# Chunk-sum forming, spilling and tile reuse for the down projection, with the spill stores moved from SP to the Activation queue

A Trainium2 kernel in raw Bass, reviewed for correctness before it was run.

## The reference

~~~python
import jax, jax.numpy as jnp
from jax import lax
import numpy as np
D_MODEL = 1024
BATCH = 1
SEQ = 512
DEPTH = 1
EPS = 1e-6
SGU_CHUNK = 128
SGU_GROUPS = 8
SGU_WIDTH = D_MODEL
SGU_GROUP_DIM = SGU_WIDTH // SGU_GROUPS
GLA_HEADS = 4
GLA_DK = D_MODEL // 2
GLA_DV = D_MODEL
GLA_HEAD_DK = GLA_DK // GLA_HEADS
GLA_HEAD_DV = GLA_DV // GLA_HEADS
GLA_LOWRANK = 16
GLA_GATE_NORMALIZER = 16.0
GLA_CHUNK = 64
D_FF = -(-(8 * D_MODEL) // (3 * 256)) * 256
IN_SIZES = (SGU_WIDTH, SGU_WIDTH, GLA_DK, GLA_DK, GLA_DV, GLA_DV, GLA_LOWRANK, D_MODEL, D_MODEL)
IN_COLS = 2 * SGU_WIDTH + 2 * GLA_DK + 2 * GLA_DV + GLA_LOWRANK + 2 * D_MODEL
kernel_name = "hybrid_gmlp_gla_gated_merge"
def rms_norm(x, w):
    xf = x.astype(jnp.float32)
    y = xf * lax.rsqrt(jnp.mean(xf * xf, axis=-1, keepdims=True) + EPS)
    return (y * w.astype(jnp.float32)).astype(x.dtype)
def layer_norm(x, w, b):
    xf = x.astype(jnp.float32)
    mu = jnp.mean(xf, axis=-1, keepdims=True)
    var = jnp.mean(jnp.square(xf - mu), axis=-1, keepdims=True)
    y = (xf - mu) * lax.rsqrt(var + EPS)
    return (y * w.astype(jnp.float32) + b.astype(jnp.float32)).astype(x.dtype)
def chunked_sgu(u, v, ln_w, ln_b, w_s, b_s):
    B, S, _ = v.shape
    n = S // SGU_CHUNK
    v = layer_norm(v, ln_w, ln_b)
    vc = v.reshape(B, n, SGU_CHUNK, SGU_GROUPS, SGU_GROUP_DIM)
    mask = jnp.tril(jnp.ones((SGU_CHUNK, SGU_CHUNK), dtype=bool))
    w = jnp.where(mask[None], w_s, jnp.zeros_like(w_s)).astype(v.dtype)
    mixed = jnp.einsum('gts,bnsgc->bntgc', w, vc) + b_s.T.astype(v.dtype)[:, :, None]
    return u * mixed.reshape(B, S, SGU_WIDTH)
def gla(q, k, v, gk, r, norm_w):
    out_dtype = q.dtype
    B, S, _ = q.shape
    n = S // GLA_CHUNK
    def heads(t, d):
        return t.astype(jnp.float32).reshape(B, n, GLA_CHUNK, GLA_HEADS, d).transpose(0, 3, 1, 2, 4)
    qh = heads(q, GLA_HEAD_DK) * (GLA_HEAD_DK ** -0.5)
    kh = heads(k, GLA_HEAD_DK)
    vh = heads(v, GLA_HEAD_DV)
    g = heads(gk, GLA_HEAD_DK)
    b = jnp.cumsum(g, axis=3)
    b_last = b[:, :, :, -1:, :]
    q_dec = qh * jnp.exp(b)
    k_dec = kh * jnp.exp(-b)
    k_end = kh * jnp.exp(b_last - b)
    mask = jnp.tril(jnp.ones((GLA_CHUNK, GLA_CHUNK), dtype=bool))
    scores = jnp.einsum('bhntd,bhnsd->bhnts', q_dec, k_dec)
    scores = jnp.where(mask, scores, 0.0)
    o_intra = jnp.einsum('bhnts,bhnsv->bhntv', scores, vh)
    kv = jnp.einsum('bhnsd,bhnsv->bhndv', k_end, vh)
    decay = jnp.exp(b_last[:, :, :, 0, :])
    def step(state, inp):
        dec, kv_n = inp
        return dec[..., None] * state + kv_n, state
    s0 = jnp.zeros((B, GLA_HEADS, GLA_HEAD_DK, GLA_HEAD_DV), jnp.float32)
    _, s_prev = lax.scan(step, s0, (jnp.moveaxis(decay, 2, 0), jnp.moveaxis(kv, 2, 0)))
    s_prev = jnp.moveaxis(s_prev, 0, 2)
    o = o_intra + jnp.einsum('bhntd,bhndv->bhntv', q_dec, s_prev)
    o = o * lax.rsqrt(jnp.mean(o * o, axis=-1, keepdims=True) + EPS) * norm_w.astype(jnp.float32)
    o = o.transpose(0, 2, 3, 1, 4).reshape(B, S, GLA_DV)
    return (o * jax.nn.silu(r.astype(jnp.float32))).astype(out_dtype)
def setup_inputs(seed: int = 0) -> dict:
    key = jax.random.key(seed)
    ks = jax.random.split(key, 24)
    L = DEPTH
    nrm = jax.random.normal
    def dense(k, fan_in, fan_out):
        return nrm(k, (L, fan_in, fan_out), jnp.float32) * fan_in ** -0.5
    def gain(k, d):
        return 1.0 + 0.05 * nrm(k, (L, d), jnp.float32)
    return {
        "x": nrm(ks[0], (BATCH, SEQ, D_MODEL), jnp.float32),
        "norm1_w": gain(ks[1], D_MODEL),
        "w_in": dense(ks[2], D_MODEL, IN_COLS),
        "b_in": 0.02 * nrm(ks[3], (L, IN_COLS), jnp.float32),
        "sgu_ln_w": gain(ks[4], SGU_WIDTH),
        "sgu_ln_b": 0.02 * nrm(ks[5], (L, SGU_WIDTH), jnp.float32),
        "sgu_w": 0.5 * SGU_CHUNK ** -0.5 * nrm(ks[6], (L, SGU_GROUPS, SGU_CHUNK, SGU_CHUNK), jnp.float32),
        "sgu_b": 1.0 + 0.1 * nrm(ks[7], (L, SGU_GROUPS, SGU_CHUNK), jnp.float32),
        "w_gk2": dense(ks[8], GLA_LOWRANK, GLA_DK),
        "b_gk": 0.1 * nrm(ks[9], (L, GLA_DK), jnp.float32),
        "gla_norm_w": gain(ks[10], GLA_HEAD_DV),
        "w_branch_a": dense(ks[11], SGU_WIDTH, D_MODEL),
        "w_branch_b": dense(ks[12], GLA_DV, D_MODEL),
        "w_out": dense(ks[13], D_MODEL, D_MODEL),
        "norm2_w": gain(ks[14], D_MODEL),
        "w_ffn_gate": dense(ks[15], D_MODEL, D_FF),
        "w_ffn_up": dense(ks[16], D_MODEL, D_FF),
        "w_ffn_down": dense(ks[17], D_FF, D_MODEL),
        "final_norm_w": 1.0 + 0.05 * nrm(ks[18], (D_MODEL,), jnp.float32),
    }
def reference(x, norm1_w, w_in, b_in, sgu_ln_w, sgu_ln_b, sgu_w, sgu_b, w_gk2, b_gk,
              gla_norm_w, w_branch_a, w_branch_b, w_out, norm2_w, w_ffn_gate, w_ffn_up,
              w_ffn_down, final_norm_w):
    split_points = [int(s) for s in np.cumsum(IN_SIZES)[:-1]]
    h = x
    for l in range(DEPTH):
        xn = rms_norm(h, norm1_w[l])
        proj = xn @ w_in[l] + b_in[l]
        u, v, q, k, vg, r, g_lr, gate_a, gate_b = jnp.split(proj, split_points, axis=-1)
        ya = chunked_sgu(jax.nn.gelu(u), jax.nn.gelu(v), sgu_ln_w[l], sgu_ln_b[l], sgu_w[l], sgu_b[l])
        gk = jax.nn.log_sigmoid((g_lr @ w_gk2[l] + b_gk[l]).astype(jnp.float32)) / GLA_GATE_NORMALIZER
        yb = gla(q, k, vg, gk, r, gla_norm_w[l])
        merged = jax.nn.sigmoid(gate_a) * (ya @ w_branch_a[l]) + jax.nn.sigmoid(gate_b) * (yb @ w_branch_b[l])
        h = h + merged @ w_out[l]
        xn2 = rms_norm(h, norm2_w[l])
        h = h + (jax.nn.silu(xn2 @ w_ffn_gate[l]) * (xn2 @ w_ffn_up[l])) @ w_ffn_down[l]
    return rms_norm(h, final_norm_w)
_drawn_inputs = setup_inputs
def setup_inputs(seed=0):
    import zlib
    import numpy as np
    out = dict(_drawn_inputs(seed))
    spreads = {}
    factors = {'b_in': 3.514,
     'sgu_ln_w': 8.0,
     'sgu_ln_b': 38.011,
     'b_gk': 4.032,
     'gla_norm_w': 3.379,
     'sgu_b': 2.785,
     'norm2_w': 2.834}
    for name, (base, spread) in spreads.items():
        noise = np.random.default_rng([zlib.crc32(name.encode()), seed]).standard_normal(out[name].shape)
        drawn = base * np.exp(spread * noise) if base else spread * noise
        out[name] = __import__('jax').numpy.asarray(drawn.astype(out[name].dtype))
    for name, factor in factors.items():
        out[name] = (out[name] * factor).astype(out[name].dtype)
    return out
~~~

## The kernel before

This version passed the check below.

Parts that the change does not touch are left out, as marked.

~~~python
from contextlib import ExitStack
import numpy as np
import concourse.bass as bass
from concourse import mybir
ALU = mybir.AluOpType
ACT = mybir.ActivationFunctionType
F32 = mybir.dt.float32
F32R = mybir.dt.float32r
BF16 = mybir.dt.bfloat16
U8 = mybir.dt.uint8
P = 128
SEQ = 512
D = 1024
TT = SEQ // P
KD = D // P
HEADS = 4
DK = 128
DV = 256
CHUNK = 64
NCH = SEQ // CHUNK
GROUPS = 8
LOWRANK = 16
DFF = 2816
KF = DFF // P
EPS = 1e-6
GATE_NORM = 16.0
KV_BANKS = (2, 3, 5)
BLK = 2048
HALF = 512
C_U, C_V, C_Q, C_K, C_VG, C_R, C_LR, C_GA, C_GB = 0, 1024, 2048, 2560, 3072, 4096, 5120, 5136, 6160
B_VG = 0
B_QK = 8
B_RU = 12
B_MERGE = 20
B_OUT = B_MERGE + 2
B_FFN = B_OUT + 4
FFN_IT = DFF // 256
PAIRS = FFN_IT - 1
HT = SEQ // 2
DOWN_CHUNKS = 2
DOWN_PAIRS = 2 * DOWN_CHUNKS
K_PLAIN = KD * DOWN_CHUNKS
DOWN_BLKS = (KF - K_PLAIN) // 2
B_DOWN = B_FFN + 2
N_BLKS = B_DOWN + DOWN_BLKS
W_MERGE, W_OUT = 20, 36
GATE_PAIRS = 3
BRANCH_PAIRS = 4
MERGE_PAIRS = GATE_PAIRS + BRANCH_PAIRS
LAST_FFN = MERGE_PAIRS + PAIRS
LAST_PAIR = LAST_FFN + DOWN_PAIRS
SKIPPED_MERGE = 2 * MERGE_PAIRS
W_DOWN = B_DOWN + SKIPPED_MERGE + 2 * PAIRS
SKIPPED = SKIPPED_MERGE + 2 * PAIRS + 2 * DOWN_PAIRS
MERGE_LOADS = ((MERGE_PAIRS + 1) // 2 * 16, MERGE_PAIRS // 2 * 16)
N_FORMED, N_HIGH, N_LOW = 11, 12, 9
A_FORMED, A_HIGH, A_LOW, A_REFILL, A_STORED = N_FORMED + 4, N_HIGH + 4, N_LOW + 4, 6, 64
K_QK, K_LR, K_R, K_U, K_GA, K_GB, K_BGK, K_GN, K_N1, K_N2, K_END = 0, 8, 9, 17, 25, 33, 41, 45, 47, 55, 63
SUM_TILES = (20, 18, 16, 14), (20, 18, 20, 18)
SUMS_IN = (6, 6, 7, 7), (8, 9, 9, 9)
WARM_UP = 10
KB = 1024
BASE = 16512
def build(nc, x, x_t, wstream, w_lr, cols, vbias, lnw, lnb, sgub, sgu_wt, w_gk2, ident_d, causal_d, finalw, out):
    with ExitStack() as ctx:
        def sb(name, kb, shape, dtype=F32):
            return nc.alloc_sbuf_tensor_at(name, shape, dtype, offset=BASE + int(kb * KB))
        def sem(name):
            return ctx.enter_context(nc.semaphore(name))
        def at(p, k, o=0):
            i, c = p
            return c * k + o if i is None else i * (2 * k) + (c * k + o)
        raw = [sb(f"raw{s}", 8 * s, [P, BLK]) for s in range(2)]
        w_hi = [sb(f"w_hi{s}", 16 + 8 * s, [P, BLK], F32R) for s in range(2)]
# ... lines 75 to 111 left out
        rt = ([sb("rt_a0", 156, [P, 4, HT]), sb("rt_a1", 172, [P, 4, HT])],
              [sb("rt_b0", 112, [P, 4, HT]), sb("rt_b1", 116, [P, 4, HT])])
        act_sum = {k: sb(f"act_sum{k}", 112 + 2 * k, [P, 4, HT]) for k in sorted(set(SUM_TILES[0] + SUM_TILES[1]))}
        sum_raw = [sb(f"sum_raw{n}", 160 + 8 * n, [P, 4, HT]) for n in range(3)]
        sum_raw.append(sb("sum_raw3", 64, [P, KD, SEQ])[:, 0:4, HT:SEQ])
# ... lines 117 to 123 left out
        SLOT = {"A11": 181, "S1": 189, "A22": 189, "S2": 197, "S4": 197, "S3": 32, "A12": 40}
# ... lines 125 to 171 left out
        down_sums = nc.dram_tensor("down_sums", (4 * DOWN_CHUNKS, P, 4 * HT), F32).ap()
        turned_sums = nc.dram_tensor("turned_sums", (4, P, 4 * HT), F32).ap()
        acc = ctx.enter_context(nc.psum_tensor("acc", [P, 8, HALF], F32))
# ... lines 175 to 214 left out
        second_t3 = sem("second_t3")
        t_stored, t_loaded, first_t_low = sem("t_stored"), sem("t_loaded"), sem("first_t_low")
        refill_high, refill_low = sem("refill_high"), sem("refill_low")
        gates_taken, branch_taken = sem("gates_taken"), sem("branch_taken")
# ... lines 219 to 227 left out
        product_done, taken, joined = sem("product_done"), sem("taken"), sem("joined")
        silp_ready, pair_ready = sem("silp_ready"), sem("pair_ready")
        first_ms_ready = sem("first_ms_ready")
        h0_low = sem("h0_low")
# ... lines 232 to 236 left out
        block = ctx.enter_context(nc.Block())
        def act_quarters(m):
            a1, a2 = act[:, KD * m:KD * m + 4, :], act[:, KD * m + 4:KD * m + 8, :]
            return a1[:, :, 0:HT], a1[:, :, HT:SEQ], a2[:, :, 0:HT], a2[:, :, HT:SEQ]
# ... lines 241 to 247 left out
        def _(sp):
# ... lines 249 to 259 left out
            sp.wait_ge(block0_low, 2)
            with sp.Fori(1, B_OUT // 2) as i:
                for s in range(2):
                    sp.wait_ge(hi_ready, i * 2 + (s - 1))
# ... lines 264 to 271 left out
            def pair_read(p):
                sp.wait_ge(op_high, at(p, 7))
                sp.wait_ge(plain_low, at(p, 3))
                sp.wait_ge(s_formed, at(p, 4))
            sp.wait_ge(t_stored, 64)
            sp.wait_ge(staged, 2 * HEADS)
            for n in range(4):
# ... lines 279 to 301 left out
            pair_read((None, MERGE_PAIRS))
            for s in range(2):
                sp.dma_start(raw[s][:, :], wstream[W_OUT + 2 + s]).then_inc(raw_landed[s], 16)
            sp.wait_ge(product_done, 7 * MERGE_PAIRS)
            for s in range(2):
                sp.dma_start(raw_ffn[s][:, :], wstream[W_OUT + 4 + s]).then_inc(ffn_landed[s], 16)
            W_FFN = W_OUT + 4
            sp.wait_ge(hi_ready, B_FFN)
            sp.wait_ge(lo_ready, B_FFN)
            pair_weights(wstream[W_FFN + 2:W_FFN + 4], 0)
            sp.wait_ge(up_done, 2)
            pair_weights(wstream[W_FFN + 4:W_FFN + 6], 1)
            def sums_away(q, ns):
                for m in range(DOWN_CHUNKS):
                    for n in ns:
                        if SUMS_IN[m][n] == q:
                            sp.wait_ge(t_formed, A_FORMED + 4 * m + n + 1)
                            sp.dma_start(down_sums[4 * m + n], act_sum[SUM_TILES[m][n]][:, :, :].rearrange("p k t -> p (k t)")
                                         ).then_inc(t_stored, 16)
            def sum_back(p, n):
                m = (p - LAST_FFN) // 2
                dst = sum_raw[n][:, :, :].rearrange("p k t -> p (k t)") if n < 3 else sum_raw[n]
                src = down_sums[4 * m + n] if n < 3 else down_sums[4 * m + n].rearrange("p (k t) -> p k t", k=4)
                sp.wait_ge(t_stored, A_STORED + 64 * DOWN_CHUNKS)
                sp.wait_ge(product_done, 7 * p + (2, 3, 4, 6)[n] - 7)
                sp.dma_start(dst, src).then_inc(sum_landed[n], 16)
            for p in range(MERGE_PAIRS + 3, LAST_PAIR + 1):
                ends = p - 2 in (LAST_FFN, LAST_FFN + 2)
                sums_away(p - 2 - MERGE_PAIRS, range(3))
                if ends:
                    for n in range(3):
                        sum_back(p - 2, n)
                pair_read((None, p - 2))
                w = W_FFN + 2 * (p - MERGE_PAIRS) if p <= LAST_FFN else W_DOWN + 2 * (p - LAST_FFN - 1)
                pair_weights(wstream[w:w + 2], p % 2)
                sums_away(p - 2 - MERGE_PAIRS, (3,))
                if ends:
                    sum_back(p - 2, 3)
            pair_read((None, LAST_PAIR - 1))
            for s in range(2):
                sp.dma_start(raw[s][:, :], wstream[B_DOWN + SKIPPED + s]).then_inc(raw_landed[s], 16)
            sp.wait_ge(hi_ready, N_BLKS - 2)
            sp.wait_ge(lo_ready, N_BLKS - 2)
            sp.dma_start(raw[0][:, :], wstream[N_BLKS + SKIPPED - 1]).then_inc(raw_landed[0], 16)
            for t in range(TT - 1):
                sp.wait_ge(vector_scaled, t + 1 if t < 2 else 4)
                sp.wait_ge(pool_scaled, min(t + 1, 2))
                sp.dma_start(out[t * P:(t + 1) * P, :], h[:, t, :]).then_inc(y_stored, 16)
# ... lines 350 to 358 left out
        def _(pool):
# ... lines 360 to 368 left out
            pool.affine_select(out=swt[:, :, :], in_=swt[:, :, :], compare_op=ALU.is_ge, fill=0.0, base=0,
                               pattern=[[0, GROUPS], [1, P]], channel_multiplier=-1).then_inc(swt_masked, 1)
            with pool.Fori(1, B_OUT // 2) as i:
                for s in range(2):
                    low(i * 2 + s, s, i * 16 + 16)
# ... lines 374 to 421 left out
            def gated_pair(p):
                q = (p[0], p[1] - MERGE_PAIRS)
                pool.wait_ge(silp_ready, at(q, 1))
                pool.tensor_tensor(act[:, bass.ds(at(q, 2), 2), :].rearrange("p a (h t) -> p (a h) t", h=2),
                                   silp[:, :, :], cq[:, :, 1, :], ALU.mult).then_inc(pair_ready, 1)
            def act_x(n, m, ks, ts):
                pool.wait_ge(refill_high, A_REFILL + n)
                k = KD * m + ks.start
                pool.tensor_tensor(xt_lo[:, ks, ts], act[:, k:k + 4, ts], xt_hi[:, ks, ts], ALU.subtract).then_inc(refill_low, 1)
            def add_pair(p):
# ... lines 432 to 434 left out
                for i in range(2):
                    c0 = n * HALF + i * HT
                    quarter = h[:, :, c0:c0 + HT]
                    pool.tensor_tensor(quarter, quarter, cq[:, 2 * i:2 * i + 2, :, :].rearrange("p j t c -> p (j t) c"),
                                       ALU.add).then_inc(h_added, 1)
            def pair(p, c, first=False):
                a12_low(c, at(p, 7, (5 if first else 4) - 7))
                if p[0] is None and p[1] == LAST_FFN:
                    act_x(1, 0, slice(0, 4), slice(0, HT))
                if not first:
                    gated_pair((p[0], p[1] - 1))
                a22_low(c, at(p, 7, 6 - 7))
                a11_low(1 - c, at(p, 7, 1))
            def down_pair(p):
                c, m = p % 2, (p - LAST_FFN - 1) // 2
                a12_low(c, 7 * p - 3)
                if p in (LAST_FFN + 1, LAST_FFN + 3):
                    act_x(3 * m + 2, m, slice(4, 8), slice(0, HT))
                elif p < LAST_PAIR:
                    act_x(3 * m + 4, m + 1, slice(0, 4), slice(0, HT))
                if p == LAST_FFN + 1:
                    gated_pair((None, LAST_FFN))
                else:
                    add_pair(p - 1)
                a22_low(c, 7 * p - 1)
                if p in (LAST_FFN + 1, LAST_FFN + 3):
                    act_x(3 * m + 3, m, slice(4, 8), slice(HT, SEQ))
                if p < LAST_PAIR:
                    a11_low(1 - c, 7 * p + 1)
            a11_low(0, 1)
            for p in range(1, MERGE_PAIRS + 1):
                merge_pair(p)
            def low_out(s):
                pool.wait_ge(hi_ready, B_OUT + s + 1)
# ... lines 469 to 475 left out
            def ffn_low(s):
                pool.wait_ge(hi_ready, B_FFN + s + 1)
                pool.tensor_tensor(w_lo[s][:, :], raw_ffn[s][:, :], w_hi[s][:, :], ALU.subtract).then_inc(lo_ready, 1)
            ffn_low(0)
            for hf in range(2):
                pool.wait_ge(xt_hi_ready, 4 + hf + 1)
                pool.tensor_tensor(xt_lo[:, 4 * hf:4 * hf + 4, 0:P], hx[:, 4 * hf:4 * hf + 4, 0:P],
                                   xt_hi[:, 4 * hf:4 * hf + 4, 0:P], ALU.subtract).then_inc(h0_low, 1)
            ffn_low(1)
            pool.wait_ge(lo_ready, B_DOWN)
            a11_low(0, 7 * MERGE_PAIRS + 1)
            pair((None, MERGE_PAIRS + 1), 0, first=True)
            with pool.Fori(1, (SUMS_IN[0][0] - 1) // 2 + 1) as i:
                for c in (1, 0):
                    pair((i, MERGE_PAIRS + 1 - c), c)
            for p in range(MERGE_PAIRS + SUMS_IN[0][0], LAST_FFN + 1):
                for m in range(DOWN_CHUNKS):
                    if 2 * (p - 1 - MERGE_PAIRS) in SUM_TILES[m]:
                        pool.wait_ge(t_stored, A_STORED + 64 * (m + 1))
                pair((None, p), p % 2)
            for p in range(LAST_FFN + 1, LAST_PAIR + 1):
                down_pair(p)
            pool.wait_ge(product_done, 7 * LAST_PAIR - 3)
            low(B_DOWN, 0, 8 * B_DOWN)
            add_pair(LAST_PAIR)
            low(B_DOWN + 1, 1, 8 * B_DOWN)
            low(N_BLKS - 1, 0, 16 * (N_BLKS // 2))
            pool.wait_ge(fw_landed, 16)
            for t in range(2):
                pool.wait_ge(acc_free, 32 + 2 * t + 2)
                pool.tensor_tensor(weighed_h[:, t, :], h[:, t, HALF:D], fw[:, HALF:D], ALU.mult).then_inc(right_weighed, 1)
# ... lines 507 to 512 left out
        def _(a):
# ... lines 514 to 580 left out
            def store_sum(n):
                a.wait_ge(t_formed, n + 1)
                a.dma_start(turned_sums[n], tx[n][:, :, :].rearrange("p k t -> p (k t)")).then_inc(t_stored, 16)
            for j in range(3):
                high2(6 + j, j % 2, block_used, 3 + j + 1)
# ... lines 586 to 596 left out
            def queries_or_keys(i):
                for j in range(2):
# ... lines 599 to 603 left out
                    high2(i * 2 + (B_QK + 2 + j), j, tile_done, i * 4 + (2 * j + 2))
                    if i == 0 and j == 0:
                        norm_root()
            queries_or_keys(0)
# ... lines 608 to 618 left out
            queries_or_keys(1)
            a.wait_ge(t_stored, 64)
            with a.Fori(0, HEADS) as i:
                def silu_r(t):
                    a.wait_ge(tile_done, i * 4 + (8 + t + 1))
# ... lines 624 to 716 left out
            def refill_t(p, n, src):
                a.wait_ge(product_done, 7 * p + (2, 3, 4, 6)[n] - 7)
                if p == 5 and n == 2:
                    a.wait_ge(second_t3, 1)
                else:
                    a.wait_ge(t_formed, 4 + 4 * ((p - 3) // 2) + (2 if p == 5 and n == 3 else n) + 1)
                a.activation(mt_hi[n][:, :, :] if n < 3 else xt_hi[:, 0:4, HT:SEQ], src, ACT.Copy).then_inc(t_high, 1)
            def merged_high(u):
# ... lines 725 to 732 left out
            def merge_pair(p):
                c = (p - 1) % 2
                n, nn = (p + 1) // 2 * 16, (p + 2) // 2 * 16
                ends = p in (3, 5)
                if ends:
# ... lines 738 to 754 left out
                if p < MERGE_PAIRS:
                    a.wait_ge(s_low, 3 if p == 1 else 4 * p - 3)
                    a21_copy(1 - c, nn)
                    a11_high(1 - c, nn)
                else:
                    a.wait_ge(plain_low, 3 * p - 3)
# ... lines 761 to 772 left out
                if p < MERGE_PAIRS:
                    a.wait_ge(product_done, 7 * p - 1)
                    s_high("S1", chain, 4 * p + 1)
                    s_high("S3", diff, 4 * p + 2)
                    a12_high(1 - c, nn)
                if ends:
                    refill_t(p, 3, y[:, 0:4, 0:HT])
# ... lines 780 to 843 left out
            def take_p1(p, first=False):
                a.wait_ge(product_done, at(p, 7, 1 - 7))
                if not first:
                    a.wait_ge(joined, at(p, 5, 1 - 10))
                a.activation(p1[:, :], bank[0][:, :], ACT.Copy).then_inc(taken, 1)
            def take_c11(p, first=False):
                a.wait_ge(product_done, at(p, 7, 5 - 7))
                if not first:
                    a.wait_ge(pair_ready, at((p[0], p[1] - MERGE_PAIRS), 1, -1))
                a.activation(cq[:, 0, :, :], bank[0][:, :].rearrange("p (g t) -> p g t", g=2), ACT.Copy).then_inc(taken, 1)
            def act_high(m, s):
                a.activation(ah[s][:, :, :], act[:, K_PLAIN + 2 * m:K_PLAIN + 2 * m + 2, :], ACT.Copy).then_inc(ah_ready, 1)
            def pair(p, c, n, nn, first=False, renewed=None):
                n, nn = n + MERGE_LOADS[c], nn + MERGE_LOADS[1 - c]
                if not first:
                    a.wait_ge(product_done, at(p, 7, -7))
                    s_high("S2", chain, at(p, 4, 3 - 4))
                take_p1(p, first)
                if renewed is not None:
                    act_x(p[1], 1, renewed, slice(0, 4), slice(0, HT))
                if not first:
                    pair_silu((p[0], p[1] - 1))
                a.wait_ge(product_done, at(p, 7, 2 - 7))
                a22_high(c, n)
                a.wait_ge(product_done, at(p, 7, 3 - 7))
                s_high("S4", chain, at(p, 4))
                a.wait_ge(s_low, at(p, 4, 1 - 4))
                a21_copy(1 - c, nn)
                a11_high(1 - c, nn)
                if renewed is not None:
                    act_t(p[1], 0)
                take_c11(p, first)
                if renewed is not None:
                    act_t(p[1], 1)
                    act_x(p[1], 5, renewed, slice(4, 8), slice(0, HT))
                a.wait_ge(product_done, at(p, 7, 6 - 7))
                s_high("S1", chain, at(p, 4, 1))
                s_high("S3", diff, at(p, 4, 2))
                a12_high(1 - c, nn)
                if renewed is not None:
                    act_t(p[1], 2)
            def act_x(p, product, m, ks, ts):
                a.wait_ge(product_done, 7 * p + product - 7)
                k = KD * m + ks.start
                a.activation(xt_hi[:, ks, ts], act[:, k:k + 4, ts], ACT.Copy).then_inc(refill_high, 1)
            def act_t(p, n):
                a.wait_ge(sum_landed[n], 16 * ((p - LAST_FFN) // 2 + 1))
                a.wait_ge(product_done, 7 * p + (2, 3, 4, 6)[n] - 7)
                dst = tb_hi[n][:, :, :] if n < 3 else xt_hi[:, 0:4, HT:SEQ]
                a.activation(dst, sum_raw[n][:, :, :], ACT.Copy).then_inc(t_high, 1)
            def down_c11(p):
                a.wait_ge(product_done, 7 * p - 2)
                if p == LAST_FFN + 1:
                    a.wait_ge(pair_ready, PAIRS)
                else:
                    a.wait_ge(h_added, 2 * (p - LAST_FFN - 1))
                a.activation(cq[:, 0, :, :], bank[0][:, :].rearrange("p (g t) -> p g t", g=2), ACT.Copy).then_inc(taken, 1)
            def down_pair(p):
                c, m = p % 2, (p - LAST_FFN - 1) // 2
                n, nn = loads(p), loads(p + 1)
                ends, last = p == LAST_FFN + 2, p == LAST_PAIR
                a.wait_ge(product_done, 7 * p - 7)
# ... lines 906 to 925 left out
                else:
                    a.wait_ge(s_low, 4 * p - 3)
                    a21_copy(1 - c, nn)
                    a11_high(1 - c, nn)
                if ends:
                    act_t(p, 0)
                down_c11(p)
                if ends:
                    act_t(p, 1)
                    act_x(p, 5, m + 1, slice(4, 8), slice(0, HT))
                if not last:
                    a.wait_ge(product_done, 7 * p - 1)
                    s_high("S1", chain, 4 * p + 1)
                    s_high("S3", diff, 4 * p + 2)
                    a12_high(1 - c, nn)
                if ends:
                    act_t(p, 2)
            pair((None, MERGE_PAIRS + 1), 0, 16, 16, first=True)
            with a.Fori(1, PAIRS // 2) as i:
                pair((i, MERGE_PAIRS), 1, i * 16, i * 16 + 16)
                pair((i, MERGE_PAIRS + 1), 0, i * 16 + 16, i * 16 + 16)
            a.wait_ge(act_ready, 2)
            pair((None, LAST_FFN), 1, 8 * PAIRS, 8 * PAIRS + 16, renewed=0)
            for p in range(LAST_FFN + 1, LAST_PAIR + 1):
                down_pair(p)
            a.wait_ge(joined, 5 * LAST_PAIR)
            a.dma_start(fw[:, :], finalw.partition_broadcast(P)).then_inc(fw_landed, 16)
            down_high(B_DOWN + 2, 0, block_used, 9 + 1)
            act_high(2, 0)
            a.activation(warm[1], eps, ACT.Sqrt)
            for t in range(TT):
                a.wait_ge(acc_free, 32 + 2 * t + 1)
                a.activation(sq_junk2[:, 0:HALF], h[:, t, 0:HALF], ACT.Square, accum_out=ms[:, t:t + 1]).then_inc(sq_sum, 1)
                a.wait_ge(sq_sum, 2 * TT + 2 * t + 1)
                a.activation(first_ms[:, t:t + 1], ms[:, t:t + 1], ACT.Identity, bias=eps, scale=1.0 / D
# ... lines 961 to 971 left out
        def _(v):
# ... lines 973 to 1040 left out
            v.memset(sct[:, :, :], 0.0).then_inc(sct_zeroed, 1)
            x11, x12 = xw[:, 0:4, 0:HT], xw[:, 0:4, HT:SEQ]
            x21, x22 = xw[:, 4:8, 0:HT], xw[:, 4:8, HT:SEQ]
            v.wait_ge(xw_scaled, KD)
            v.tensor_tensor(tx[0][:, :, :], x12, x11, ALU.subtract).then_inc(t_formed, 1)
            v.wait_ge(t_formed, 1)
            v.tensor_tensor(tx[1][:, :, :], x22, tx[0][:, :, :], ALU.subtract).then_inc(t_formed, 1)
            v.tensor_tensor(tx[2][:, :, :], x22, x12, ALU.subtract).then_inc(t_formed, 1)
            v.wait_ge(t_formed, 3)
            v.tensor_tensor(tx[3][:, :, :], x21, tx[1][:, :, :], ALU.subtract).then_inc(t_formed, 1)
            v.wait_ge(xt_ready, 4)
            v.wait_ge(t_formed, 4)
# ... lines 1053 to 1260 left out
            def merge_pair(p):
                c, nn = (p - 1) % 2, (p + 2) // 2 * 16
                m = (p - 3) // 2
                ends, last = p in (3, 5), p == MERGE_PAIRS
# ... lines 1265 to 1286 left out
                s_low_of("S4", chain, 7 * p)
                if not last:
                    v.wait_ge(s_low, 4 * p)
                    form_s1(1 - c, nn, p + 1)
                if last:
                    merged_sum(0)
                if p not in (1, 6):
                    merge_u3(p)
                merge_c22(p)
                if not last:
                    form_s3(1 - c)
                if last:
# ... lines 1299 to 1308 left out
                merge_c21(p)
                if not last:
                    s_low_of("S1", chain, 7 * p + 2)
                    if p != 5:
# ... lines 1313 to 1387 left out
            def join_c22(p, first=False):
                if not first:
                    v.wait_ge(pair_ready, at((p[0], p[1] - MERGE_PAIRS), 1, -1))
                v.wait_ge(joined, at(p, 5, 2 - 5))
                quarter(3, 2, u3).then_inc(joined, 1)
            def join_c21(p):
                v.wait_ge(product_done, at(p, 7, 6 - 7))
                quarter(2, 3, u2).then_inc(joined, 1)
            def join_c12(p):
                v.wait_ge(product_done, at(p, 7))
                quarter(1, 2, u2).then_inc(joined, 1)
            def act_low(m, s):
                v.wait_ge(ah_ready, m + 1)
                v.tensor_tensor(al[s][:, :, :], act[:, K_PLAIN + 2 * m:K_PLAIN + 2 * m + 2, :], ah[s][:, :, :], ALU.subtract
                                ).then_inc(al_ready, 1)
            def act_sums(q):
                for m in range(DOWN_CHUNKS):
                    x11, x12, x21, x22 = act_quarters(m)
                    t1, t2, t3, t4 = (act_sum[k][:, :, :] for k in SUM_TILES[m])
                    if SUMS_IN[m][0] == q:
                        v.wait_ge(pair_ready, 4 * m + 3)
                        if m:
                            v.wait_ge(t_stored, A_STORED + 64)
                        v.tensor_tensor(t1, x12, x11, ALU.subtract).then_inc(t_formed, 1)
                    if SUMS_IN[m][1] == q:
                        v.wait_ge(t_formed, A_FORMED + 4 * m + 1)
                        v.tensor_tensor(t2, x22, t1, ALU.subtract).then_inc(t_formed, 1)
                    if SUMS_IN[m][2] == q:
                        if m:
                            v.wait_ge(t_stored, A_STORED + 64 + 32)
                            v.wait_ge(t_formed, A_FORMED + 4 * m + 2)
                        v.tensor_tensor(t3, x22, x12, ALU.subtract).then_inc(t_formed, 1)
            def act_t4(q):
                for m in range(DOWN_CHUNKS):
                    if SUMS_IN[m][3] == q:
                        x21 = act_quarters(m)[2]
                        t1, t2, t3, t4 = (act_sum[k][:, :, :] for k in SUM_TILES[m])
                        v.wait_ge(t_formed, A_FORMED + 4 * m + 2)
                        if m:
                            v.wait_ge(t_stored, A_STORED + 64 + 32)
                        v.tensor_tensor(t4, x21, t2, ALU.subtract).then_inc(t_formed, 1)
            def act_t_low_of(m, n):
                dst, hi = (tb_lo[n][:, :, :], tb_hi[n][:, :, :]) if n < 3 else (xt_lo[:, 0:4, HT:SEQ], xt_hi[:, 0:4, HT:SEQ])
                v.wait_ge(t_high, A_HIGH + 4 * m + n + 1)
                v.tensor_tensor(dst, sum_raw[n][:, :, :], hi, ALU.subtract).then_inc(t_low, 1)
            def pair(p, c, nn, first=False, q=None):
                nn = nn + MERGE_LOADS[1 - c]
                if not first:
                    form_s2(c)
                    join_c12((p[0], p[1] - 1))
                    s_low_of("S2", chain, at(p, 7, 5 - 7))
                    v.wait_ge(s_low, at(p, 4, 3 - 4))
                    form_s4(c)
                if q is not None:
                    act_sums(q)
                join_u2(p)
                if first:
                    join_u3(p)
                s_low_of("S4", chain, at(p, 7))
                v.wait_ge(s_low, at(p, 4))
                form_s1(1 - c, nn, at(p, 1, 1))
                if not first:
                    join_u3(p)
                join_c22(p, first)
                form_s3(1 - c)
                if q is not None:
                    act_t4(q)
                if q == PAIRS:
                    act_t_low_of(0, 0)
                join_c21(p)
                if q == PAIRS:
                    act_t_low_of(0, 1)
                s_low_of("S1", chain, at(p, 7, 2))
                s_low_of("S3", diff, at(p, 7, 3))
                v.wait_ge(s_low, at(p, 4, 1))
            def down_c22(p):
                if p == LAST_FFN + 1:
                    v.wait_ge(pair_ready, PAIRS)
                else:
                    v.wait_ge(h_added, 2 * (p - LAST_FFN - 1))
                v.wait_ge(joined, 5 * p - 3)
                quarter(3, 2, u3).then_inc(joined, 1)
            def down_pair(p):
# ... lines 1471 to 1493 left out
                else:
                    form_s3(1 - c)
                if ends:
                    act_t_low_of(m + 1, 0)
                join_c21((None, p))
                if ends:
                    act_t_low_of(m + 1, 1)
                if not last:
                    s_low_of("S1", chain, 7 * p + 2)
                    s_low_of("S3", diff, 7 * p + 3)
                    v.wait_ge(s_low, 4 * p + 1)
            pair((None, MERGE_PAIRS + 1), 0, 16, first=True)
            with v.Fori(1, (SUMS_IN[0][0] - 1) // 2 + 1) as i:
                pair((i, MERGE_PAIRS), 1, i * 16 + 16)
                pair((i, MERGE_PAIRS + 1), 0, i * 16 + 16)
            for q in range(SUMS_IN[0][0], PAIRS + 1):
                pair((None, MERGE_PAIRS + q), (q - 1) % 2, 16 * (q // 2 + 1), q=q)
            for p in range(LAST_FFN + 1, LAST_PAIR + 1):
                down_pair(p)
            join_c12((None, LAST_PAIR))
            act_low(2, 0)
            v.wait_ge(fw_landed, 16)
            v.wait_ge(h_added, 2 * DOWN_PAIRS)
            def add_half(t, hf):
                v.wait_ge(acc_done, 24 + 2 * t + hf + 1)
                hs = h[:, t, hf * HALF:(hf + 1) * HALF]
                v.tensor_tensor(hs, bank[2 * t + hf][:, :], hs, ALU.add).then_inc(acc_free, 1)
            def root(t):
# ... lines 1522 to 1543 left out
        def _(pe):
# ... lines 1545 to 1561 left out
            def block_N(s, lh, ll, first, last, before=None, between=None, order=range(TT)):
                wh, wl = wn(w_hi, s), wn(w_lo, s)
                for t in order:
                    if before is not None:
                        before(t)
                    for hf in range(2):
                        cs = slice(hf * HALF, (hf + 1) * HALF)
                        for k in range(2):
                            ts = slice(t * P, (t + 1) * P)
                            dst = bank[2 * t + hf][:, :]
                            pe.matmul(dst, lh[:, k, ts], wh[:, k, cs], start=(first and k == 0), stop=False)
                            pe.matmul(dst, lh[:, k, ts], wl[:, k, cs], start=False, stop=False)
                            mm = pe.matmul(dst, ll[:, k, ts], wh[:, k, cs], start=False, stop=(last and k == 1))
                        if last:
                            mm.then_inc(acc_done, 1)
                        if between is not None and hf == 0:
                            between(t)
                if not last:
                    mm.then_inc(block_used, 1)
            pe.sem_inc(acc_free, 8)
            pe.wait_ge(ones_set, 1)
            with pe.Fori(0, WARM_UP):
                pe.matmul(bank[7][:, 0:P], ones_dv[:, :], ones_dv[:, :], start=True, stop=True)
            pe.wait_ge(xw_hi_ready, 1)
            def first_products(c, k, lh, w):
                for hf in range(2):
                    cs = slice(hf * HALF, (hf + 1) * HALF)
                    if c == 0 and k == 0 and lh is xw_hi:
                        pe.wait_ge(first_half_hi if w is w_hi else block0_low, hf + 1)
                    for t in range(TT):
                        mm = pe.matmul(bank[2 * t + hf][:, :], lh[:, 2 * c + k, t * P:(t + 1) * P], wn(w, c)[:, k, cs],
                                       start=(c == 0 and k == 0 and lh is xw_hi and w is w_hi), stop=False)
                return mm
            first_products(0, 0, xw_hi, w_hi)
# ... lines 1596 to 1725 left out
            for j in range(2):
                arrived(B_MERGE + j)
                for t in range(2):
# ... lines 1729 to 1735 left out
                    tile_T(bank[n][:, :], wk(w_hi, j), wk(w_lo, j), t, xt_hi, xt_lo).then_inc(tile_done, 1)
            x11 = (xt_hi[:, 0:4, 0:HT], xt_lo[:, 0:4, 0:HT])
            x21 = (xt_hi[:, 4:8, 0:HT], xt_lo[:, 4:8, 0:HT])
            x22 = (xt_hi[:, 4:8, HT:SEQ], xt_lo[:, 4:8, HT:SEQ])
            t4 = (xt_hi[:, 0:4, HT:SEQ], xt_lo[:, 0:4, HT:SEQ])
            def product(name, x, b, start):
                wh, wl = op_hi[name], op_lo[name]
                for g in range(2):
                    dst = bank[b][:, g * HT:(g + 1) * HT]
                    for k in range(4):
                        pe.matmul(dst, wh[:, g, k, :], x[0][:, k, :], start=(start and g == 0 and k == 0), stop=False,
                                  skip_group_check=True)
                        pe.matmul(dst, wh[:, g, k, :], x[1][:, k, :], start=False, stop=False, skip_group_check=True)
# ... lines 1749 to 1752 left out
            def merge_pair(p):
# ... lines 1754 to 1758 left out
                else:
                    pe.wait_ge(taken, 2 * p - 2)
                if renewed is not None:
                    pe.wait_ge(refill_low, 3 * renewed + 1)
                product("A11", x11, 0, True)
                pe.wait_ge(s_low, 4 * p - 3)
                if p == 1:
                    pe.wait_ge(first_t_low, 1)
                    pe.wait_ge(tile_free, 4 + 27)
                else:
                    pe.wait_ge(joined, 5 * p - 5)
                if renewed is not None:
                    pe.wait_ge(t_low, 4 * renewed + 2)
                product("S1", mt1, 2, True)
                pe.wait_ge(s_low, 4 * p + ((2 if p == 1 else 3) - 4))
                if p == 1:
                    pe.wait_ge(first_t_low, 2)
                if renewed is not None:
                    pe.wait_ge(t_low, 4 * renewed + 3)
                product("S2", mt2, 1, True)
                pe.wait_ge(s_low, 4 * p - 1)
                if p == 1:
                    pe.wait_ge(first_t_low, 3)
                    pe.wait_ge(tile_free, 4 + 28)
                if renewed is not None:
                    pe.wait_ge(t_low, 4 * renewed + 4)
                product("S3", mt3, 3, True)
                pe.wait_ge(plain_low, 3 * p - 1)
                pe.wait_ge(taken, 2 * p - 1)
                if renewed is not None:
                    pe.wait_ge(refill_low, 3 * renewed + 2)
                product("A12", x21, 0, False)
                pe.wait_ge(plain_low, 3 * p)
                pe.wait_ge(joined, 5 * p - 3)
                if p == 1:
                    pe.wait_ge(t_low, 1)
                if renewed is not None:
                    pe.wait_ge(t_low, 4 * renewed + 5)
                product("A22", t4, 3, False)
                pe.wait_ge(s_low, 4 * p)
                pe.wait_ge(joined, 5 * p - 2)
                if renewed is not None:
                    pe.wait_ge(refill_low, 3 * renewed + 3)
                product("S4", x22, 2, False)
# ... lines 1803 to 1862 left out
            t1, t2, t3 = ((tb_hi[n], tb_lo[n]) for n in range(3))
            def pair(p, first=False):
                pe.wait_ge(op_high, p * 7 + (1 - 7))
                pe.wait_ge(plain_low, p * 3 + (1 - 3))
# ... lines 1867 to 1980 left out
def kernel(x, norm1_w, w_in, b_in, sgu_ln_w, sgu_ln_b, sgu_w, sgu_b, w_gk2, b_gk, gla_norm_w,
# ... lines 1982 to 2026 left out
    aps = {k: nc.dram_tensor(k, a.shape, mybir.dt.from_np(a.dtype), kind="ExternalInput").ap() for k, a in arrays.items()}
    aps["out"] = nc.dram_tensor("out", (SEQ, D), F32, kind="ExternalOutput").ap()
# ... lines 2029 to 2032 left out
~~~

## The change

The change re-plans how the four Strassen-style sums of each 8-column activation chunk are formed and sent to DRAM while the FFN pairs are still running. Each of pairs 6 to 9 now forms two sums on Vector after `form_s3`, and Activation stores those two at the end of the same pair. The sums need only three spare tiles of `act` (16, 18 and 20) instead of four. SP is freed from the stores, and reading chunk 0 back waits only for chunk 0's stores.

~~~diff
--- before.py
+++ after.py
@@ -55,10 +55,11 @@
 MERGE_LOADS = ((MERGE_PAIRS + 1) // 2 * 16, MERGE_PAIRS // 2 * 16)
 N_FORMED, N_HIGH, N_LOW = 11, 12, 9
 A_FORMED, A_HIGH, A_LOW, A_REFILL, A_STORED = N_FORMED + 4, N_HIGH + 4, N_LOW + 4, 6, 64
 K_QK, K_LR, K_R, K_U, K_GA, K_GB, K_BGK, K_GN, K_N1, K_N2, K_END = 0, 8, 9, 17, 25, 33, 41, 45, 47, 55, 63
-SUM_TILES = (20, 18, 16, 14), (20, 18, 20, 18)
-SUMS_IN = (6, 6, 7, 7), (8, 9, 9, 9)
+SUM_TILES = (20, 18, 16, 18), (18, 20, 20, 18)
+SUM_ORDER = (0, 1, 2, 3), (0, 2, 1, 3)
+FIRST_SUMS = 6
 WARM_UP = 10
 KB = 1024
 BASE = 16512
 def build(nc, x, x_t, wstream, w_lr, cols, vbias, lnw, lnb, sgub, sgu_wt, w_gk2, ident_d, causal_d, finalw, out):
@@ -310,32 +311,23 @@
             sp.wait_ge(lo_ready, B_FFN)
             pair_weights(wstream[W_FFN + 2:W_FFN + 4], 0)
             sp.wait_ge(up_done, 2)
             pair_weights(wstream[W_FFN + 4:W_FFN + 6], 1)
-            def sums_away(q, ns):
-                for m in range(DOWN_CHUNKS):
-                    for n in ns:
-                        if SUMS_IN[m][n] == q:
-                            sp.wait_ge(t_formed, A_FORMED + 4 * m + n + 1)
-                            sp.dma_start(down_sums[4 * m + n], act_sum[SUM_TILES[m][n]][:, :, :].rearrange("p k t -> p (k t)")
-                                         ).then_inc(t_stored, 16)
             def sum_back(p, n):
                 m = (p - LAST_FFN) // 2
                 dst = sum_raw[n][:, :, :].rearrange("p k t -> p (k t)") if n < 3 else sum_raw[n]
                 src = down_sums[4 * m + n] if n < 3 else down_sums[4 * m + n].rearrange("p (k t) -> p k t", k=4)
-                sp.wait_ge(t_stored, A_STORED + 64 * DOWN_CHUNKS)
+                sp.wait_ge(t_stored, A_STORED + 64 * (m + 1))
                 sp.wait_ge(product_done, 7 * p + (2, 3, 4, 6)[n] - 7)
                 sp.dma_start(dst, src).then_inc(sum_landed[n], 16)
             for p in range(MERGE_PAIRS + 3, LAST_PAIR + 1):
                 ends = p - 2 in (LAST_FFN, LAST_FFN + 2)
-                sums_away(p - 2 - MERGE_PAIRS, range(3))
                 if ends:
                     for n in range(3):
                         sum_back(p - 2, n)
                 pair_read((None, p - 2))
                 w = W_FFN + 2 * (p - MERGE_PAIRS) if p <= LAST_FFN else W_DOWN + 2 * (p - LAST_FFN - 1)
                 pair_weights(wstream[w:w + 2], p % 2)
-                sums_away(p - 2 - MERGE_PAIRS, (3,))
                 if ends:
                     sum_back(p - 2, 3)
             pair_read((None, LAST_PAIR - 1))
             for s in range(2):
@@ -452,8 +444,9 @@
                     act_x(3 * m + 2, m, slice(4, 8), slice(0, HT))
                 elif p < LAST_PAIR:
                     act_x(3 * m + 4, m + 1, slice(0, 4), slice(0, HT))
                 if p == LAST_FFN + 1:
+                    pool.wait_ge(t_stored, A_STORED + 64 * DOWN_CHUNKS)
                     gated_pair((None, LAST_FFN))
                 else:
                     add_pair(p - 1)
                 a22_low(c, 7 * p - 1)
@@ -484,15 +477,14 @@
             ffn_low(1)
             pool.wait_ge(lo_ready, B_DOWN)
             a11_low(0, 7 * MERGE_PAIRS + 1)
             pair((None, MERGE_PAIRS + 1), 0, first=True)
-            with pool.Fori(1, (SUMS_IN[0][0] - 1) // 2 + 1) as i:
+            with pool.Fori(1, (FIRST_SUMS - 1) // 2 + 1) as i:
                 for c in (1, 0):
                     pair((i, MERGE_PAIRS + 1 - c), c)
-            for p in range(MERGE_PAIRS + SUMS_IN[0][0], LAST_FFN + 1):
-                for m in range(DOWN_CHUNKS):
-                    if 2 * (p - 1 - MERGE_PAIRS) in SUM_TILES[m]:
-                        pool.wait_ge(t_stored, A_STORED + 64 * (m + 1))
+            for p in range(MERGE_PAIRS + FIRST_SUMS, LAST_FFN + 1):
+                if p - 1 >= MERGE_PAIRS + 8:
+                    pool.wait_ge(t_stored, A_STORED + 64 * (p - 1 - MERGE_PAIRS - 7))
                 pair((None, p), p % 2)
             for p in range(LAST_FFN + 1, LAST_PAIR + 1):
                 down_pair(p)
             pool.wait_ge(product_done, 7 * LAST_PAIR - 3)
@@ -852,9 +844,9 @@
                     a.wait_ge(pair_ready, at((p[0], p[1] - MERGE_PAIRS), 1, -1))
                 a.activation(cq[:, 0, :, :], bank[0][:, :].rearrange("p (g t) -> p g t", g=2), ACT.Copy).then_inc(taken, 1)
             def act_high(m, s):
                 a.activation(ah[s][:, :, :], act[:, K_PLAIN + 2 * m:K_PLAIN + 2 * m + 2, :], ACT.Copy).then_inc(ah_ready, 1)
-            def pair(p, c, n, nn, first=False, renewed=None):
+            def pair(p, c, n, nn, first=False, renewed=None, q=None):
                 n, nn = n + MERGE_LOADS[c], nn + MERGE_LOADS[1 - c]
                 if not first:
                     a.wait_ge(product_done, at(p, 7, -7))
                     s_high("S2", chain, at(p, 4, 3 - 4))
@@ -881,8 +873,18 @@
                 s_high("S3", diff, at(p, 4, 2))
                 a12_high(1 - c, nn)
                 if renewed is not None:
                     act_t(p[1], 2)
+                if q is not None and q < PAIRS:
+                    store_sums(q)
+            def store_sums(q):
+                m = (q - FIRST_SUMS) // 2
+                for i in range(2):
+                    i += 2 * ((q - FIRST_SUMS) % 2)
+                    n = SUM_ORDER[m][i]
+                    a.wait_ge(t_formed, A_FORMED + 4 * m + i + 1)
+                    a.dma_start(down_sums[4 * m + n], act_sum[SUM_TILES[m][n]][:, :, :].rearrange("p k t -> p (k t)")
+                                ).then_inc(t_stored, 16)
             def act_x(p, product, m, ks, ts):
                 a.wait_ge(product_done, 7 * p + product - 7)
                 k = KD * m + ks.start
                 a.activation(xt_hi[:, ks, ts], act[:, k:k + 4, ts], ACT.Copy).then_inc(refill_high, 1)
@@ -940,13 +942,15 @@
                     a12_high(1 - c, nn)
                 if ends:
                     act_t(p, 2)
             pair((None, MERGE_PAIRS + 1), 0, 16, 16, first=True)
-            with a.Fori(1, PAIRS // 2) as i:
+            with a.Fori(1, (FIRST_SUMS - 1) // 2 + 1) as i:
                 pair((i, MERGE_PAIRS), 1, i * 16, i * 16 + 16)
                 pair((i, MERGE_PAIRS + 1), 0, i * 16 + 16, i * 16 + 16)
             a.wait_ge(act_ready, 2)
-            pair((None, LAST_FFN), 1, 8 * PAIRS, 8 * PAIRS + 16, renewed=0)
+            for q in range(FIRST_SUMS, PAIRS + 1):
+                pair((None, MERGE_PAIRS + q), (q - 1) % 2, 16 * ((q + 1) // 2), 16 * (q // 2 + 1),
+                     renewed=0 if q == PAIRS else None, q=q)
             for p in range(LAST_FFN + 1, LAST_PAIR + 1):
                 down_pair(p)
             a.wait_ge(joined, 5 * LAST_PAIR)
             a.dma_start(fw[:, :], finalw.partition_broadcast(P)).then_inc(fw_landed, 16)
@@ -1400,33 +1404,32 @@
                 v.wait_ge(ah_ready, m + 1)
                 v.tensor_tensor(al[s][:, :, :], act[:, K_PLAIN + 2 * m:K_PLAIN + 2 * m + 2, :], ah[s][:, :, :], ALU.subtract
                                 ).then_inc(al_ready, 1)
             def act_sums(q):
-                for m in range(DOWN_CHUNKS):
-                    x11, x12, x21, x22 = act_quarters(m)
-                    t1, t2, t3, t4 = (act_sum[k][:, :, :] for k in SUM_TILES[m])
-                    if SUMS_IN[m][0] == q:
-                        v.wait_ge(pair_ready, 4 * m + 3)
-                        if m:
-                            v.wait_ge(t_stored, A_STORED + 64)
-                        v.tensor_tensor(t1, x12, x11, ALU.subtract).then_inc(t_formed, 1)
-                    if SUMS_IN[m][1] == q:
-                        v.wait_ge(t_formed, A_FORMED + 4 * m + 1)
-                        v.tensor_tensor(t2, x22, t1, ALU.subtract).then_inc(t_formed, 1)
-                    if SUMS_IN[m][2] == q:
-                        if m:
-                            v.wait_ge(t_stored, A_STORED + 64 + 32)
-                            v.wait_ge(t_formed, A_FORMED + 4 * m + 2)
-                        v.tensor_tensor(t3, x22, x12, ALU.subtract).then_inc(t_formed, 1)
-            def act_t4(q):
-                for m in range(DOWN_CHUNKS):
-                    if SUMS_IN[m][3] == q:
-                        x21 = act_quarters(m)[2]
-                        t1, t2, t3, t4 = (act_sum[k][:, :, :] for k in SUM_TILES[m])
-                        v.wait_ge(t_formed, A_FORMED + 4 * m + 2)
-                        if m:
-                            v.wait_ge(t_stored, A_STORED + 64 + 32)
-                        v.tensor_tensor(t4, x21, t2, ALU.subtract).then_inc(t_formed, 1)
+                m = (q - FIRST_SUMS) // 2
+                x11, x12, x21, x22 = act_quarters(m)
+                t1, t2, t3, t4 = (act_sum[k][:, :, :] for k in SUM_TILES[m])
+                if q == FIRST_SUMS:
+                    v.wait_ge(pair_ready, 3)
+                    v.tensor_tensor(t1, x12, x11, ALU.subtract).then_inc(t_formed, 1)
+                    v.wait_ge(t_formed, A_FORMED + 1)
+                    v.tensor_tensor(t2, x22, t1, ALU.subtract).then_inc(t_formed, 1)
+                if q == FIRST_SUMS + 1:
+                    v.tensor_tensor(t3, x22, x12, ALU.subtract).then_inc(t_formed, 1)
+                    v.wait_ge(t_formed, A_FORMED + 2)
+                    v.wait_ge(t_stored, A_STORED + 32)
+                    v.tensor_tensor(t4, x21, t2, ALU.subtract).then_inc(t_formed, 1)
+                if q == FIRST_SUMS + 2:
+                    v.wait_ge(pair_ready, 7)
+                    v.wait_ge(t_stored, A_STORED + 64)
+                    v.tensor_tensor(t1, x12, x11, ALU.subtract).then_inc(t_formed, 1)
+                    v.tensor_tensor(t3, x22, x12, ALU.subtract).then_inc(t_formed, 1)
+                if q == FIRST_SUMS + 3:
+                    v.wait_ge(t_formed, A_FORMED + 5)
+                    v.wait_ge(t_stored, A_STORED + 64 + 32)
+                    v.tensor_tensor(t2, x22, t1, ALU.subtract).then_inc(t_formed, 1)
+                    v.wait_ge(t_formed, A_FORMED + 7)
+                    v.tensor_tensor(t4, x21, t2, ALU.subtract).then_inc(t_formed, 1)
             def act_t_low_of(m, n):
                 dst, hi = (tb_lo[n][:, :, :], tb_hi[n][:, :, :]) if n < 3 else (xt_lo[:, 0:4, HT:SEQ], xt_hi[:, 0:4, HT:SEQ])
                 v.wait_ge(t_high, A_HIGH + 4 * m + n + 1)
                 v.tensor_tensor(dst, sum_raw[n][:, :, :], hi, ALU.subtract).then_inc(t_low, 1)
@@ -1437,10 +1440,8 @@
                     join_c12((p[0], p[1] - 1))
                     s_low_of("S2", chain, at(p, 7, 5 - 7))
                     v.wait_ge(s_low, at(p, 4, 3 - 4))
                     form_s4(c)
-                if q is not None:
-                    act_sums(q)
                 join_u2(p)
                 if first:
                     join_u3(p)
                 s_low_of("S4", chain, at(p, 7))
@@ -1449,10 +1450,10 @@
                 if not first:
                     join_u3(p)
                 join_c22(p, first)
                 form_s3(1 - c)
-                if q is not None:
-                    act_t4(q)
+                if q is not None and q < PAIRS:
+                    act_sums(q)
                 if q == PAIRS:
                     act_t_low_of(0, 0)
                 join_c21(p)
                 if q == PAIRS:
@@ -1502,12 +1503,12 @@
                     s_low_of("S1", chain, 7 * p + 2)
                     s_low_of("S3", diff, 7 * p + 3)
                     v.wait_ge(s_low, 4 * p + 1)
             pair((None, MERGE_PAIRS + 1), 0, 16, first=True)
-            with v.Fori(1, (SUMS_IN[0][0] - 1) // 2 + 1) as i:
+            with v.Fori(1, (FIRST_SUMS - 1) // 2 + 1) as i:
                 pair((i, MERGE_PAIRS), 1, i * 16 + 16)
                 pair((i, MERGE_PAIRS + 1), 0, i * 16 + 16)
-            for q in range(SUMS_IN[0][0], PAIRS + 1):
+            for q in range(FIRST_SUMS, PAIRS + 1):
                 pair((None, MERGE_PAIRS + q), (q - 1) % 2, 16 * (q // 2 + 1), q=q)
             for p in range(LAST_FFN + 1, LAST_PAIR + 1):
                 down_pair(p)
             join_c12((None, LAST_PAIR))
~~~

## The check

The check is the build for the chip, then a run in the instruction-level simulator with its race detector on. The run must end, and the outputs must be finite and agree with the reference within bounds. The ways it can end:

A. it passes
B. a data race: two accesses to the same memory (SBUF, PSUM or DRAM) that nothing orders, a PSUM bank conflict among them
C. a semaphore race: a wait that different increments can meet, or an increment or clear that is not ordered with a wait and can change what the wait sees
D. deadlock or hang: instructions wait on each other for ever, whether the build finds the cycle, the simulator stops, or the run times out
E. NaN or inf turns up in an output or on the way
F. wrong values: finite, but they differ from the reference by more than the check allows
G. a read of memory that was never written or still holds another tile's data, or an access out of bounds
H. the build refuses the kernel: no space, an operand or instruction that the hardware rules do not allow, or a check of the builder such as low-precision accumulation
I. the chip stops the program with an error

## The review, before the run

Constants: MERGE_PAIRS = 7, PAIRS = 10, LAST_FFN = 17, LAST_PAIR = 21, A_FORMED = 15, A_STORED = 64. An `act_sum[k]` tile is 4 KB and covers `act[k:k+2]`.

**Loop split on Activation.** `Fori(1, 3)` covers pairs 9 to 12, and the Python loop covers 13 to 17.
- For even q, `16 * ((q + 1) // 2)` equals the old `i*16`. For odd q it equals `i*16+16`.
- q = 10 gives 80 and 96, as before. The slot `(q - 1) % 2` also agrees. Safe.
- `act_ready` is only waited on earlier. Its producer is not shown, but it appears to belong to FFN block 0.

**t_formed.** One engine increments it in order.
- Chunk 0: t1 = 16, t2 = 17, t3 = 18, t4 = 19.
- Chunk 1: t1 = 20, t3 = 21, t2 = 22, t4 = 23.
- `store_sums` waits for 16 to 23 in that order, and SUM_ORDER `(0, 2, 1, 3)` maps to the right tiles. Safe.

**Tile contents.**
- Chunk 0: t4 is formed in place over t2 (tile 18). The old chunk 1 did the same.
- Chunk 1: t2 reads t1 from tile 18 and overwrites t3 in tile 20. t4 then overwrites t1. The waits on 20 and 22, with the wait for `t_stored` ≥ 160 ahead of t2's overwrite of t3, cover the same-engine dependences. The arithmetic is unchanged.

**Pool's overwrite of the tiles.**
- Pair 16 writes `act[16:18]` after t_stored ≥ 128.
- Pair 17 writes `act[18:20]` after 192.
- Pair 18 writes `act[20:22]` after 192. Safe.

**Deadlock.**
- Pool at pair 17 needs Activation's end of pair 16. That needs Vector's `act_sums(9)`, which needs 160 from Activation's end of pair 15.
- `join_c22` needs only gated pair 8, which is in Pool's pair 16.
- No wait points forward.

**SP read-back.** 128 for chunk 0 covers all its stores. Chunk 1's stores cannot start until Vector has passed its own wait for 128. The `product_done` guards on the destinations are kept. Safe.

**t_stored inside a chunk.** This semaphore is shared by up to four DMAs, so a partial threshold is sound only if every further store is ordered after that wait or after the stores that it counts.

- q = 9 waits for 160, which is t1 and t3 of chunk 1. The next store needs t_formed ≥ 22, which Vector produces only after that wait. Safe.
- q = 8 waits for 128, the whole of chunk 0. Safe.
- q = 7 is different. Vector first runs `v.tensor_tensor(t3, x22, x12, ALU.subtract).then_inc(t_formed, 1)`, raising t_formed to 18. Only then does it run `v.wait_ge(t_stored, A_STORED + 32)`, i.e. 96, meant as "t1 and t2 stored".
- Activation's `store_sums(7)` begins with i = 2 and waits for `A_FORMED + 0 + 2 + 1` = 18. It may therefore issue t3's store while Vector is still at the wait for 96.
- Activation never waits for the stores of t1 and t2 before this point. They went out at the end of pair 13, and no other wait orders their completion before t3's issue.
- Three DMAs can then add to the count from 64. The value 96 can come from t1+t2, t1+t3, t2+t3, or a mix of partial increments.
- The Trainium skill's DMA page says completion is not FIFO per issuing engine, and that a later DMA on a shared semaphore can fill an earlier one's count.
- If t2's store is the late one, t4 overwrites tile 18 under it.

In simulated time t1 and t2 were issued about a whole pair earlier, so values would probably come out right. The ordering, however, rests on time alone. The old plan never had this shape: its chunk 0 used four separate tiles, and its wait for 160 preceded the forming of t3. Moving the wait for 96 above t3's subtract would close it.

Shapes, dtypes, PSUM banks and numerics are unchanged. The `SUMS_IN` uses in view are all replaced, and `act_sum[14]` is no longer allocated or used.

Least trusted place: the wait for 96 in `act_sums` at `q == FIRST_SUMS + 1`.

A 0.22, B 0.08, C 0.60, D 0.04, E 0.005, F 0.02, G 0.015, H 0.015, I 0.005.

Forecast: C.

## The result

The version failed with a semaphore race.

~~~text
SemaphoreRace: Activation (I-1570) increments semaphore 202:t_stored from 96 to 112 and is not ordered after DVE (I-2819)'s wait for it >= 96, which can be met by Activation (I-1536) (incremented it to 80), Activation (I-1538) (incremented it to 96) and also by Activation (I-1538) (incremented it to 96) and this update: on hardware the wait may pass after either.
~~~

## The repair

A later version passed the same check. Against the failing version:

~~~diff
--- before.py
+++ after.py
@@ -1408,21 +1408,21 @@
                 m = (q - FIRST_SUMS) // 2
                 x11, x12, x21, x22 = act_quarters(m)
                 t1, t2, t3, t4 = (act_sum[k][:, :, :] for k in SUM_TILES[m])
                 if q == FIRST_SUMS:
                     v.wait_ge(pair_ready, 3)
                     v.tensor_tensor(t1, x12, x11, ALU.subtract).then_inc(t_formed, 1)
                     v.wait_ge(t_formed, A_FORMED + 1)
                     v.tensor_tensor(t2, x22, t1, ALU.subtract).then_inc(t_formed, 1)
                 if q == FIRST_SUMS + 1:
-                    v.tensor_tensor(t3, x22, x12, ALU.subtract).then_inc(t_formed, 1)
                     v.wait_ge(t_formed, A_FORMED + 2)
                     v.wait_ge(t_stored, A_STORED + 32)
+                    v.tensor_tensor(t3, x22, x12, ALU.subtract).then_inc(t_formed, 1)
                     v.tensor_tensor(t4, x21, t2, ALU.subtract).then_inc(t_formed, 1)
                 if q == FIRST_SUMS + 2:
                     v.wait_ge(pair_ready, 7)
                     v.wait_ge(t_stored, A_STORED + 64)
                     v.tensor_tensor(t1, x12, x11, ALU.subtract).then_inc(t_formed, 1)
                     v.tensor_tensor(t3, x22, x12, ALU.subtract).then_inc(t_formed, 1)
                 if q == FIRST_SUMS + 3:
                     v.wait_ge(t_formed, A_FORMED + 5)
                     v.wait_ge(t_stored, A_STORED + 64 + 32)
~~~

## Why

**The fault.** In the `q == FIRST_SUMS + 1` branch of `act_sums`, Vector runs these lines in this order:

- `v.tensor_tensor(t3, x22, x12, ALU.subtract).then_inc(t_formed, 1)`
- `v.wait_ge(t_formed, A_FORMED + 2)`
- `v.wait_ge(t_stored, A_STORED + 32)`
- the subtract that forms t4

With `SUM_TILES[0] = (20, 18, 16, 18)`, t4 goes into tile 18, over t2. The wait for 64 + 32 = 96 is meant to say that the stores of t1 and t2 have both landed.

**The counts.** `t_stored` stands at 64 before the chunk sums. Activation runs `store_sums(6)` at the end of pair 13. With `SUM_ORDER[0] = (0, 1, 2, 3)` it issues the store of t1 (64 to 80) and of t2 (80 to 96). These match I-1536 and I-1538 in the message.

At the end of pair 14, `store_sums(7)` starts with i = 2 and waits for `t_formed` ≥ 15 + 0 + 2 + 1 = 18. Vector's t3 subtract, which raises `t_formed` to 18, is issued before Vector reaches the wait for 96. Activation can therefore issue t3's store (96 to 112, matching I-1570) while the wait is still open.

Nothing in Activation's printed code between the stores of t1 and t2 and the store of t3 waits for the first two to complete. Three increments of 16 can thus be outstanding against a wait that needs two. The message names t2 plus t3 as the second way to 96; t1 plus t3 gives the same sum. The Trainium skill's page "DMA: Bandwidth & Descriptors" says that two DMAs in flight on one semaphore can fill each other's count, and that completion is not in order per issuing engine.

The set the message names lacks only t1, whose tile 20 is not rewritten until after the wait for 128. The sets that matter for data lack part of t2's store, since t4 overwrites tile 18.

**The repair.** It moves the t3 subtract below `v.wait_ge(t_stored, A_STORED + 32)`. `t_formed` now reaches 18 only after Vector has passed that wait. Activation's wait for 18 then puts t3's store after it. Only t1 and t2 can meet 96, so this is a real ordering and not a silenced check.

It closes no cycle: the stores of t1 and t2 are issued at the end of Activation's pair 13 and wait on `t_formed` for 16 and 17, both raised in the `FIRST_SUMS` branch, and the repaired version ran to its end.

The wait for `t_formed` ≥ 17 also ends up ahead of t3. Its place relative to t3 plays no part; it still guards t4's read of t2. The other changes (the store move to Activation, the Pool waits, the split loops, the chunk 1 order) stay as they were, and that version passed.

**Not settled.** Nothing shown tells what values the failing version would have produced, how near the stores come to overlapping, or what the later start of t3 costs in time.

## On a chip

It could do harm: if t3's increments stand in for t2's, t4 can overwrite tile 18 while t2's store still reads it, and `down_sums[1]` can then receive wrong rows. This rests on the code and on the skill's DMA page, which reports stale data on trn2 from two in-flight DMAs sharing one semaphore. Since t1 and t2 are issued about a pair earlier it may be rare, and nothing shown measures that.

## The review in hindsight

The review was right. The deciding step was to test each partial threshold on `t_stored` by asking whether a further store could already be in flight. At q = 7 it saw that t3's increment of `t_formed` to 18 comes before the wait for 96, and that 18 is exactly what `store_sums(7)` waits for. The tool's message names that same wait and the third store, and the repair is the move the review proposed: "Moving the wait for 96 above t3's subtract would close it."

The same test also cleared the neighbouring waits, 128 at q = 8 and 160 at q = 9, because there the next store depends on something formed after the wait. The repaired version, which leaves both alone, passed.

One weakness is in the odds. The review kept 0.22 on a pass after working out that only time ordered the third store. The check runs a race detector, so the remark that values "would probably come out right" had little bearing on the forecast. It did name the harmful case: "If t2's store is the late one, t4 overwrites tile 18 under it."

## What to carry to other kernels

When several DMAs count on one semaphore, check every wait for less than the full total: any further DMA on that semaphore must be ordered after that wait or after the DMAs that it counts. Trace what releases the next DMA. If the waiting engine itself releases it on an earlier line, the threshold can be met by the wrong set of transfers. Look for this especially when buffers are merged so that a new partial wait appears after a producer's signal; here, placing the wait before that signal restored the order, because that signal was what released the next store.
